# A change to a kernel

A Trainium2 kernel in raw Bass. Each change is traced through the code before it is run; then its result is given, and at the end why.

## The inputs

From the reference program:

~~~python
D_MODEL = 1024
BATCH = 1
SEQ = 512
DEPTH = 1
POOL_WINDOWS = (2, 4, 8, 16)
POOL_GROUPS = len(POOL_WINDOWS)
POOL_WIDTH = D_MODEL // 2
POOL_GW = POOL_WIDTH // POOL_GROUPS
N_HEADS = 16
HEAD_DIM = 64
N_KV_GROUPS = 2
HPG = N_HEADS // N_KV_GROUPS
NSA_WIDTH = N_HEADS * HEAD_DIM
KV_WIDTH = N_KV_GROUPS * HEAD_DIM
CMP_LEN = 32
CMP_STRIDE = 16
CMP_HIDDEN = 256
SEL_BLOCK = 64
N_SEL = 16
WINDOW = 512
Q_BLOCK = 64
SEL_BONUS = 1e4
NEG_INF = -1e30
ROPE_THETA = 10000.0
D_FF = 4 * D_MODEL
RMS_EPS = 1e-6
IN_SIZES = (POOL_WIDTH, NSA_WIDTH, KV_WIDTH, KV_WIDTH, KV_WIDTH, KV_WIDTH, KV_WIDTH, KV_WIDTH, 3 * N_HEADS, 2 * D_MODEL)
N_IN = sum(IN_SIZES)
IN_SPLITS = tuple(int(v) for v in np.cumsum(IN_SIZES)[:-1])
N_FOX_HEADS = 8
N_SB_HEADS = 8
FOX_WIDTH = N_FOX_HEADS * HEAD_DIM
SB_WIDTH = N_SB_HEADS * HEAD_DIM
N_GROUPS = 4
EXPERTS_PER_GROUP = 4
N_EXPERTS = N_GROUPS * EXPERTS_PER_GROUP
TOP_K_EXPERTS = 2
D_FF_EXPERT = D_MODEL // 2
Q_BLOCK_2 = 128
N_MOD = 6
def setup_inputs(seed=0):
    out = dict(first_inputs(seed))
    for name, value in second_inputs(seed + 1).items():
        if name != "x":
            out[name + "_2"] = value
    return out
def setup_inputs(seed=0):
    import zlib
    import numpy as np
    out = dict(_drawn_inputs(seed))
    spreads = {}
    factors = {'pe_k': 8.0,
     'pe_v': 2.815,
     'ada_b_2': 3.143,
     'norm1_g_2': 8.0,
     'b_forget_2': 8.0,
     'norm2_g_2': 4.841,
     'router_group_b_2': 64.0,
     'router_expert_b_2': 8.0,
     'final_g_2': 7.649}
    for name, (base, spread) in spreads.items():
        noise = np.random.default_rng([zlib.crc32(name.encode()), seed]).standard_normal(out[name].shape)
        drawn = base * np.exp(spread * noise) if base else spread * noise
        out[name] = jnp.asarray(drawn.astype(out[name].dtype))
    for name, factor in factors.items():
        out[name] = (out[name] * factor).astype(out[name].dtype)
    return out
~~~

## The kernel

This version passes the check below. Parts that the changes do not touch are left out, as marked.

~~~python
from contextlib import ExitStack
import numpy as np
import concourse.bass as bass
from concourse import mybir
F32 = mybir.dt.float32
F32R = mybir.dt.float32r
BF16 = mybir.dt.bfloat16
I32 = mybir.dt.int32
U32 = mybir.dt.uint32
ALU = mybir.AluOpType
ACT = mybir.ActivationFunctionType
AX = mybir.AxisListType.X
S = 512
# ... lines 14 to 32 left out
    def up(self, *keys):
        self.n += self.step
        for k in keys:
            self.at[k] = self.n
        return self.sem, self.step
# ... lines 38 to 68 left out
def flat(a):
    return a.rearrange("p a b -> p (a b)")
def hif(ap):
    return ap.bitcast(F32)
# ... lines 73 to 122 left out
def build_program(nc, t, ctx):
    def sb(name, shape, dt=F32):
        return ctx.enter_context(nc.sbuf_tensor(name, shape, dt))
# ... lines 126 to 131 left out
    RH = sb("RH", [128, 2, 8, S], F32R)
    with nc.sbuf_tensor("RA", [128, 2, 8, S], F32R) as RA:
        pass
    RAW2 = sb("RAW2", [128, 8, 1024])
    RAW = sb("RAW", [128, NRAW, 1024])
    X = sb("X", [128, 8, S])
# ... lines 138 to 144 stand in the diff
    identf = sb("identf", [128, 128])
    rotT = sb("rotT", [128, 128])
    onesf = sb("onesf", [128, 128])
    sltm = sb("sltm", [128, 128])
    identb = sb("identb", [128, 128], BF16)
    maskb = sb("maskb", [128, 128], BF16)
    maskt = sb("maskt", [128, 128], BF16)
    trib = sb("trib", [128, 128], BF16)
    onesb = sb("onesb", [128, 128], BF16)
    vecs = sb("vecs", [128, 64])
    modt = sb("modt", [128, 48])
    gsc = sb("gsc", [128, 32])
    small = sb("small", [128, 64])
# ... lines 158 to 163 stand in the diff
    POS = sb("POS", [128, 8], U32)
    SRC = sb("SRC", [128, 16], U32)
    SLOTS = sb("SLOTS", [128, NUNIT, 2], U32)
    EXI = sb("EXI", [1, 8], I32)
    SLOT1 = sb("SLOT1", [128, 1], U32)
    SLOT23 = sb("SLOT23", [128, 2], U32)
    ps = Psum([ctx.enter_context(nc.psum_tensor(f"ps{i}", [128, 512], F32))[:, :] for i in range(8)])
    P = mark("pe_done")
    HI = mark("act_weights_hi")
    A = mark("act_done")
    LOV = mark("dve_weights_lo")
    V = mark("dve_done")
# ... lines 176 to 178 left out
    LD = {n: mark(f"landed_{n}", 16) for n in (
        "vecs", "onesf", "identf", "rotT", "tab", "sltm", "maskb", "maskz", "maskt", "pe2", "mcb", "cw2",
# ... lines 181 to 198 left out
    raws += [flat(M[:, 2 * j:2 * j + 2, :]) for j in range(4)] + [flat(PC[:, 2:4, :]), TB[:, 2, 0:1024]]
    NWIDE = NRAW + 14
    raws += [PB[:, 0, 0:1024], PB[:, 1, 0:1024], TB[:, 0, 0:1024], TB[:, 1, 0:1024]]
    NADA = len(raws) - NWIDE
    WCS = [NRAW + j for j in (0, 1, 4, 5, 6, 10, 12)] + [len(raws)]
    raws += [flat(PC[:, 0:2, :])]
    ring_of = {"w_c": 2, "ada": 1}
    before = [sum(p[0] not in ring_of for p in plan[:n]) for n in range(moe0 + 1)]
# ... lines 207 to 251 left out
    def hi_half(act, n):
# ... lines 253 to 255 left out
        act.activation(RS[:, spl[n], 0, :], raws[slot[n]], ACT.Copy).then_inc(*HI.up(n))
    def lo_half(eng, n, mark):
        s = spl[n]
        eng.wait_ge(*HI(n))
        if n == GATES:
            r, h = (a.rearrange("p (k c) -> p k c", c=128) for a in (raws[slot[n]], RS[:, s, 0, :]))
            eng.tensor_tensor(h[:, :, 64:112], r[:, :, 0:48], hif(h[:, :, 0:48]), ALU.subtract).then_inc(*mark.up(n))
            return
        eng.tensor_tensor(RS[:, s, 1, :], raws[slot[n]], hif(RS[:, s, 0, :]), ALU.subtract).then_inc(*mark.up(n))
# ... lines 265 to 280 left out
    ROOTS, SHIFTS = RH[0:96, 0, 6, :], flat(RA[0:96, 1, 6:8, :])
# ... lines 282 to 284 left out
    PN = [[PB[:, 0, :], PB[:, 1, :]], [TB[:, 2, :], flat(M[:, 4:7, :])[:, 0:1280]]]
    F2 = PB[:, 0, 0:1024].rearrange("p (g n) -> p g n", g=2)
    FP = (PB[:, 1, 0:992], TB[:, 0, 0:992])
    CW2 = TB[:, 2, 0:384].rearrange("p (c n) -> p c n", c=2)
    CTB = TB[:, 2, 384:508]
    MCB = RAW2[:, 2, 0:128]
# ... lines 291 to 296 stand in the diff
    gts = GTS.rearrange("p (i h b) -> p i h b", i=4, b=3)
    mcb = MCB.rearrange("p (i n) -> p i n", i=4)
    UU, UA, UB, UC = PB[:, 0, 0:512], PB[:, 0, 512:1024], PB[:, 1, 0:512], PB[:, 1, 512:1024]
    WP, ICT = TB[:, 0, 0:512], TB[:, 1, 0:64]
    CA = small[:, 8:16]
    ACC = [flat(M[:, 2 * j:2 * j + 2, :]) for j in range(4)] + [flat(PC[:, 2 * j:2 * j + 2, :]) for j in range(2)]
    MROW = [TAB[:, 0, :], TAB[:, 1, :], VV[:, 0, :]]
    MT = flat(VBK[:, :, :])[0:48, 0:128]
    ADB = RT[:, 512:560]
    QP = PC
    KP = [M[:, k, :] for k in range(4)] + [RAW2[:, 2 + k // 2, 512 * (k % 2):512 * (k % 2) + 512] for k in range(4)]
    VA = [VV[:, 0, :], VV[:, 1, :], TAB[:, 0, :], TAB[:, 1, :]]
    IB = [[M[:, 3, 384:512], M[:, 2, 256:512], M[:, 3, 0:384], M[:, 7, :]],
          [M[:, 1, 384:512], M[:, 2, 0:256], M[:, 1, 0:384], M[:, 0, :]]]
    FAW, FAS = TB[:, 2, 0:256], M[:, 7, :]
    RW, RK, IO = flat(VBK[:, :, :])[:, 0:256], flat(KCZ[:, :, :])[:, 0:96], flat(VBK[:, :, :])[:, 256:384]
    SUM4 = RK[:, 64:84]
    G2, GF, G2B = flat(TAB[:, :, :]), flat(VV[:, :, :]), flat(TMP[:, 2:4, :])
    SH, SHB = flat(VV[:, :, :]), flat(PC[:, 0:2, :])
    RD, RBW = KCZ[0:32, 3, 0:32], PE2[:, 0:20]
# ... lines 317 to 319 left out
    XIN1 = flat(VV[:, :, :])
    HROWS = [PB[:, 0, 0:1024], PB[:, 1, 0:1024], TB[:, 0, 0:1024], TB[:, 1, 0:1024]]
    XIN, YOUT = [PB[:, 0, 0:1024], PB[:, 1, 0:1024]], [TB[:, 0, 0:1024], TB[:, 1, 0:1024]]
    XH = [RH[:, :, 0:2, :], RH[:, :, 2:4, :]]
    AH = [RH[:, :, 4, :], RH[:, :, 5, :]]
    GU = [PC[:, 0, :], PC[:, 1, :]]
# ... lines 326 to 328 left out
    IO4 = IO.unsqueeze(1).broadcast_to([128, 4, 128])
    PICKT = flat(VBK[:, :, :])
    OX = [[flat(PC[:, 0:2, :]), flat(PC[:, 2:4, :])], [flat(TMP[:, 0:2, :]), flat(TMP[:, 2:4, :])],
          [PB[:, 0, 0:1024], PB[:, 1, 0:1024]], [TB[:, 0, 0:1024], TB[:, 1, 0:1024]]]
    down14 = [raws[slot[IDX["w_down", (14, c)]]] for c in range(4)]
    OB = [down14[0:2], [flat(TMP[:, 0:2, :]), flat(TMP[:, 2:4, :])], down14[2:4], [PB[:, 0, 0:1024], PB[:, 1, 0:1024]]]
# ... lines 335 to 339 left out
    for name, w in (("gm", 4), ("gh", 16), ("gm2", 4), ("em", 64), ("es", 16), ("m1", 4), ("o1", 16), ("m1b", 4),
                    ("e2", 16), ("m2", 4), ("o2", 16), ("m2b", 4), ("o12", 16), ("oe0", 64), ("oe1", 64), ("rank", 80), ("xe", 16),
                    ("xa", 16), ("xi", 16), ("base", 16), ("vl", 64), ("pos", 8), ("ej", 8), ("cj", 112), ("mm", 64), ("gx", 16),
                    ("gs", 4), ("ex", 4), ("no0", 4), ("r0", 4), ("no1", 4), ("r1", 4), ("tk", 4), ("s0", 4), ("s1", 4), ("r15", 4), ("w15", 4), ("w15b", 4), ("no2", 4)):
# ... lines 344 to 347 left out
    CMP_STEPS = {"soft": {20: 2, 25: 3}, "scores": {11: 0, 13: 1, 17: 2, 22: 3},
                 "turn": {12: 0, 14: 1, 18: 2, 23: 3}, "back": {15: 0, 17: 1, 21: 2, 26: 3}}
    def compressed(slot, **steps):
        for name in ("back", "turn", "soft", "scores"):
            if name in steps and slot in CMP_STEPS[name]:
                steps[name](CMP_STEPS[name][slot])
# ... lines 354 to 360 left out
    def tensor(pe):
# ... lines 362 to 472 left out
        def row_sums(key, acc, banks=ALL8):
            b = take(key, banks)
            for i in range(4):
                last = pe.matmul(b[:, i:i + 1], acc[:, 128 * i:128 * i + 128], onesf[:, 0:1], start=True, stop=True)
            last.then_inc(*P.up(key))
        def spread_sums(key, acc, banks=ALL8):
            pe.matmul(take(key, banks), onesf[:, :], acc, start=True, stop=True).then_inc(*P.up(key))
        def spread(key, ready, col, banks=ALL8):
            b = take(key, banks)
            pe.wait_ge(*V(ready))
            for i in range(4):
                last = pe.matmul(b[:, 128 * i:128 * i + 128], NR[:, col + i:col + i + 1].broadcast_to([128, 128]),
# ... lines 485 to 503 left out
        def first_sums():
            pe.wait_ge(*LD["onesf"](0))
# ... lines 506 to 510 left out
        def compress_in():
# ... lines 512 to 514 left out
            for c in range(4):
# ... lines 516 to 518 left out
                for q in range(4):
                    lp = 4 * c + q
                    for kv in range(2):
                        last = pe.matmul(b[64 * kv:64 * kv + 62, 0:256], FP[kv][:, lp * 62:lp * 62 + 62],
                                         raws[slot[ns[kv]]][:, q * 256:q * 256 + 256], start=(lp == 0), stop=(lp == 15),
                                         skip_group_check=True)
# ... lines 525 to 529 left out
        def compress_out():
            b = take(("ck", 0), B67)
# ... lines 532 to 535 left out
            last.then_inc(*P.up(("ck", 0)))
            b = take(("ck", 1), B67)
# ... lines 538 to 541 left out
            last.then_inc(*P.up(("ck", 1)))
        def compress_rot():
            b = take(("ckr", 0), B67)
            pe.wait_ge(*V(("ev", ("ck", 0))))
            pe.matmul(b[:, 0:62], rotT[:, :], T0, start=True, stop=True).then_inc(*P.up(("ckr", 0)))
        def cmp_scores(Q):
# ... lines 548 to 551 left out
            for a in range(2):
                for p in range(2):
                    j = 2 * a + p
                    last = pe.matmul(b[32 * j:32 * j + 32, :], KCZ[:, 2 * g + p, :], X[:, 2 * Q + a, :], start=True,
# ... lines 556 to 562 left out
        def cmp_back(Q):
            W = SCW[Q % 2]
            b = take(("cb", Q), B67 if Q < 1 else (6,) if Q == 1 else RB)
            pe.wait_ge(*V(("cw", Q)))
            transposes(b, [(b[:, 128 * i:128 * i + 128], W[:, 128 * i:128 * i + 128]) for i in range(4)], ("cb", Q))
        def ring(n):
            return RB6 if n < 3 else RB
        def nsa_scores(s):
            pr, br = s // 2, s % 2
            if br == 0:
                pe.wait_ge(*V(("q", pr)))
            if s < 2:
                pe.wait_ge(*A(("k", 8 + br)))
            for i in (3, 2, 0, 1):
                x, o = NBK[i]
                w = 128 * (i + 1)
                for a in range(2):
                    b = ps["ns", s, a, x] if o else take(("ns", s, a, x), ring(s))
                    h = slice(64 * a, 64 * a + 64)
                    pe.matmul(b[:, o:o + w], X[h, pr, 128 * i:128 * i + 128], Kd[h, br, (pr // 4 + a) % 2, 0:w], start=True,
# ... lines 583 to 593 left out
                                            PN[s % 2][a][:, c:c + 128], identf[:, :])
                    if j != 1:
                        last.then_inc(*P.up(("ntp", s, a, x)))
        def nsa_values(s):
            pr, br = s // 2, s % 2
# ... lines 599 to 608 stand in the diff
            for j in range(4):
                x, _ = TPX[j]
                for a in range(2):
                    if j < 3:
                        pe.wait_ge(*freed(("ntp", s, a, x)))
                    last = pe.matmul(b[64 * a:64 * a + 64, 128 * j:512],
                                     VV[:, br, 128 * j + 64 * (pr // 4):128 * j + 64 * (pr // 4) + 64],
                                     TB[:, a, PACK[j]:PACK[j] + 512 - 128 * j], start=False, stop=False,
                                     skip_group_check=True)
            last.then_inc(*P.up(("npv", s)))
        def gates():
# ... lines 620 to 623 left out
            for k in range(8):
                pe.matmul(b[0:112, :], RS[:, s, 0, 128 * k:128 * k + 112], RH[:, 0, k, :], start=(k == 0), stop=(k == 7),
                          skip_group_check=True)
                last = pe.matmul(b[0:48, :], RS[:, s, 0, 128 * k:128 * k + 48], RH[:, 1, k, :], start=False, stop=(k == 7),
                                 skip_group_check=True)
# ... lines 629 to 634 left out
        for i, u in enumerate(QKV):
# ... lines 636 to 656 left out
            compressed(i, scores=cmp_scores, turn=cmp_turn, back=cmp_back)
        fin(QKV[14])
        for n in range(18):
# ... lines 660 to 670 left out
            compressed(15 + n, scores=cmp_scores, turn=cmp_turn, back=cmp_back)
# ... lines 672 to 695 left out
        def modulation(J):
            b = take(("ada", J), (7,))
            pe.wait_ge(*V(("ada", 16 * J + 15)))
            for c in range(4):
                last = pe.matmul(b[32 * c:32 * c + 1, :], onesf[:, 0:1],
                                 ACC[2 * J + c // 2][:, 512 * (c % 2):512 * (c % 2) + 512], start=True, stop=True,
                                 skip_group_check=True)
# ... lines 703 to 723 left out
        def forget(ks):
            for k in ks:
                pe.wait_ge(*V(("ev", ("w_ff2", 24 + k))))
                last = pe.matmul(ps["fa"][32 * (k % 4):32 * (k % 4) + 32, :], FAW[:, 32 * k:32 * k + 32], X[:, k, :],
                                 start=(k < 4), stop=(k >= 4), skip_group_check=True)
            last.then_inc(*P.up("fa"))
        b = take(("rms", 4), RB)
        for j, (ready, acc) in enumerate(((V(("sq4", 6)), SQ2), (A(("sq4a", 7)), TMP[:, 3, :]))):
            pe.wait_ge(*ready)
            for i in range(4):
                last = pe.matmul(b[:, i:i + 1], acc[:, 128 * i:128 * i + 128], onesf[:, 0:1], start=(i == j == 0),
                                 stop=(j == 1), skip_group_check=True)
# ... lines 736 to 755 left out
        def pair_scores(n):
# ... lines 757 to 759 left out
            for both in ((3, 2), (0, 1)):
                for i in both:
                    x, o = NBK[i]
                    for a in range(2):
                        b = ps["pk", n, a, x] if o else take(("pk", n, a, x), RB)
                        h = slice(64 * a, 64 * a + 64)
                        pe.matmul(b[:, o:o + 128 * (i + 1)], QP[h, p, 128 * i:128 * i + 128], KP[n][h, 0:128 * (i + 1)],
                                  start=True, stop=False, skip_group_check=True)
                for i in both:
                    x, o = NBK[i]
                    for a in range(2):
                        last = pe.matmul(ps["pk", n, a, x][:, o + 128 * i:o + 128 * i + 128], identb[:, :],
                                         (maskb if n < 4 else maskt)[:, :], start=False, stop=True,
                                         skip_group_check=True)
# ... lines 774 to 789 left out
        def pair_values(n):
            b = take(("po", n), (7,))
            pe.wait_ge(*V(("ev", ("w2_va" if n < 4 else "w2_vb", 3))))
            for j in range(4):
                x, _ = TPX[j]
                for a in range(2):
# ... lines 796 to 798 left out
                    last = pe.matmul(b[64 * a:64 * a + 64, 128 * j:512], VA[j][:, h:h + 64],
                                     TB[:, a, PACK[j]:PACK[j] + 512 - 128 * j], start=(j == 0), stop=(j == 3),
                                     skip_group_check=True)
# ... lines 802 to 862 left out
        pe.matmul(b[:, 0:32], onesf[0:32, :], RD, start=True, stop=True).then_inc(*P.up("bias_rows"))
# ... lines 864 to 866 left out
        def token_rows(i, hf, bank):
            b = take(("hr", i, hf), (bank,))
            pe.wait_ge(*A(("xg", 4 * hf + 3)))
            for k in range(4):
                pe.matmul(b[:, 128 * k:128 * k + 128], M[:, 4 * hf + k, 128 * i:128 * i + 128], identf[:, :], start=(k == 0),
                          stop=False, is_transpose=True, skip_group_check=True)
        def shifted_rows(i, hf):
# ... lines 874 to 876 left out
            pe.matmul(ps["hr", i, hf][:, :], ROOTS[:, 128 * i:128 * i + 128], SHIFTS[:, 512 * hf:512 * hf + 512], start=False, stop=True,
                      skip_group_check=True).then_inc(*P.up(("hr", i, hf)))
        b = take("logits", (7,))
        pe.wait_ge(*G("rwg"))
        for k in range(8):
            pe.wait_ge(*V(("ev", ("w2_out", k))))
            last = pe.matmul(b[32 * (k % 4):32 * (k % 4) + 32, :], RW[:, 32 * k:32 * k + 32], X[:, k, :], start=(k < 4),
                             stop=(k >= 4), skip_group_check=True)
        last.then_inc(*P.up("logits"))
        b = take(("rms", 5), (4,))
        for i in range(4):
            if i % 2 == 0:
                pe.wait_ge(*V(("sq5", 7, i // 2)))
            last = pe.matmul(b[:, i:i + 1], RST[:, 128 * i:128 * i + 128], onesf[:, 0:1], start=True, stop=True)
# ... lines 891 to 901 left out
        for i in range(4):
            last = pe.matmul(b[0:96, 128 * i:128 * i + 128], hif(STACKS)[:, 96 * i:96 * i + 96], identf[:, :], start=True, stop=True)
# ... lines 904 to 917 left out
        for i in range(4):
            for ii in range(i + 1):
                pe.matmul(b[:, 16 * i:16 * i + 16], trib[:, :] if ii == i else onesb[:, :],
                          MB[:, 16 * ii:16 * ii + 16], start=(ii == 0 and i == 0), stop=False, skip_group_check=True)
        for ii in range(4):
            last = pe.matmul(b[:, 64:80], onesb[:, :], MB[:, 16 * ii:16 * ii + 16], start=False, stop=(ii == 3),
                             skip_group_check=True)
# ... lines 925 to 928 left out
        def slot_list(key, *us):
            b = take(key, (7,))
            for c, u in enumerate(us):
                pe.wait_ge(*V(("pick", u)))
                for i in range(4):
                    for x in range(2):
                        last = pe.matmul(b[:, c:c + 1], PICKL[u % 2][:, i, :], TKB[:, 2 * i + x:2 * i + x + 1],
                                         start=(c == i == x == 0), stop=(i == 3 and x == 1), skip_group_check=True)
            last.then_inc(*P.up(key))
        def first_rows():
            for hf in range(2):
# ... lines 940 to 944 left out
                for i in range(4):
# ... lines 946 to 948 left out
                    for k in range(4):
                        c = 512 * hf + 128 * k
                        last = pe.matmul(b[:, 128 * k:128 * k + 128], HROWS[i][:, c:c + 128], PICK[0][i],
                                         start=(i == k == 0), stop=(i == 3), skip_group_check=True)
# ... lines 953 to 964 left out
        def up(u, name, bi):
            d = XH[u % 2]
            b = take((name, u), (bi,))
            for c in range(4):
                if u == 0 and name == "w_up":
                    if c == 2:
                        slot_list("list23", 2, 3)
                        prep(1)
                n = IDX[name, (u, c)]
                s = spl[n]
                pe.wait_ge(*HI(n))
                for kk in range(2):
                    k = 2 * c + kk
                    if k in (0, 4) and name == "w_gate":
                        pe.wait_ge(*V(("xh", u, k // 4)))
                    xh, xlo = (d[:, x, k // 4, 128 * (k % 4):128 * (k % 4) + 128] for x in (0, 1))
                    wh, wl = (RS[:, s, x, 512 * kk:512 * kk + 512] for x in (0, 1))
                    pe.matmul(b[:, :], xh, wh, start=(k == 0), stop=False)
                    pe.matmul(b[:, :], xlo, wh, start=False, stop=False)
                    if kk == 0:
                        pe.wait_ge(*lo(n))
                    last = pe.matmul(b[:, :], xh, wl, start=False, stop=(k == 7))
                last.then_inc(*P.up(("fed", n), (name, u)))
# ... lines 988 to 1043 left out
        def residual(i, hf):
            b = take(("z", i, hf), (((0, 1), (2, 7), (3, 4), (5, 6))[i][hf],))
            for k in range(4):
                pe.matmul(b[:, 128 * k:128 * k + 128], X[:, 4 * hf + k, 128 * i:128 * i + 128], identf[:, :], start=(k == 0),
                          stop=False, is_transpose=True, skip_group_check=True)
        experts(0, 16)
        for i in range(4):
            for hf in range(2):
# ... lines 1052 to 1055 left out
                pe.matmul(ps["z", i, hf][:, :], PICKT[:, 128 * i:128 * i + 128], YOUT[1][:, 512 * hf:512 * hf + 512],
                          start=False, stop=True, skip_group_check=True).then_inc(*P.up(("z", i, hf)))
# ... lines 1058 to 1065 left out
    def scalar(act):
        def evict(key, out, func=ACT.Copy, rows=slice(0, 128), cols=slice(0, 512), also=(), **kw):
            act.wait_ge(*P(key))
            act.activation(out, ps[key][rows, cols], func, **kw).then_inc(*A.up(("ev", key), *also))
# ... lines 1070 to 1080 left out
        act.activation(small[:, 24:25], small[:, 1:2], ACT.Copy).then_inc(*A.up("table"))
        act.wait_ge(*LD["vecs"](0))
        for k in range(8):
            if k % 2 == 0:
                act.wait_ge(*XL[k // 2](0))
            act.activation(RH[:, 0, k, :], X[:, k, :], ACT.Copy, scale=GM_VECS(VG_MIX, k)).then_inc(*A.up(("h", k)))
            if k in (1, 7):
                hi_half(act, k // 7)
        def rope_turn(u):
# ... lines 1090 to 1092 left out
            for r in range(0, 128, 32):
                f = r ^ 32
                act.activation(TMP[r:r + 32, 2 + u % 2, :], ps["w_qkv", u][f:f + 32, :], ACT.Copy,
                               scale=(0.125 if u < 8 else 1.0) * (1 if r & 32 else -1)).then_inc(
                    *A.up(("turned_halves", u), ("ev", ("w_qkv", u))))
        def fin(u):
            if u is not None and u < 10:
                rope_turn(u)
            if pend[0] in (12, 13):
                evict(("vt", pend[0]), VV[:, pend[0] - 12, :])
            elif pend[0] in (8, 9):
                act.wait_ge(*V(("k", pend[0])))
                for p in range(2):
                    act.activation(Kd[64 * p:64 * p + 64, pend[0] - 8, 1, :], Kd[64 - 64 * p:128 - 64 * p, pend[0] - 8, 0, :],
                                   ACT.Copy).then_inc(*A.up(("k", pend[0])))
            pend[0] = u
            if u == 14:
                act.wait_ge(*P(("w_qkv", 14)))
                act.activation(TMP[0:48, 2, :], ps["w_qkv", 14][64:112, :], ACT.Copy).then_inc(*A.up("glo"))
                act.wait_ge(*V(("ev", ("w_qkv", 14))))
                act.activation(TMP[0:48, 0, :], TMP[0:48, 0, :], ACT.Sigmoid).then_inc(*A.up(("gsig", 14)))
        def cmp_scores(Q):
            if Q >= 2:
                act.wait_ge(*P(("ct", Q - 2)))
            evict(("cs", Q), SCQ[Q % 2])
        def cmp_turn(Q):
            W = SCW[Q % 2]
            act.wait_ge(*V(("cmax", Q)))
            act.activation(W, W, ACT.Exp).then_inc(*A.up(("cexp", Q)))
# ... lines 1122 to 1128 stand in the diff
                    pd = PN[n % 2][a][:, OFF[i]:OFF[i] + 128 * (i + 1)]
                    mx, sm = (stat[:, x, 2 * (n % 2) + a, i:i + 1] for x in (0, 1))
                    act.wait_ge(*V(("nmx", n, a, i)))
                    act.activation(pd, pd, ACT.Exp, bias=mx, scale=-1.0, accum_out=sm).then_inc(*A.up(("nex", n, a, i)))
        def nsa_scale(n, a):
            act.wait_ge(*V(("nwt", n, a)))
            pd = PN[n % 2][a][:, OFF[3]:OFF[3] + 512]
            act.activation(pd, pd, ACT.Copy, scale=stat[:, 2, 2 * (n % 2) + a, 3:4]).then_inc(*A.up(("npt", n, a)))
# ... lines 1137 to 1140 left out
        for i, u in enumerate(QKV):
# ... lines 1142 to 1156 left out
            elif i == 3:
                evict(("rmsb", 1), RST)
            for f in FIN.get(i, ()):
                fin(f)
            if i == 7:
                act.wait_ge(*V("scz2"))
                for kv in range(2):
                    r = slice(64 * kv, 64 * kv + 62)
                    evict("ch", HID[r, :], ACT.Gelu_apprx_tanh, r, slice(0, 256), ["hid"])
# ... lines 1166 to 1171 left out
            compressed(i, scores=cmp_scores, turn=cmp_turn, back=cmp_back)
        for n in range(18):
# ... lines 1174 to 1179 left out
            for a in range(2):
                if 1 <= n <= 16:
                    evict(("ntp", n - 1, a, 2), TB[:, a, 1024:1280], cols=slice(0, 256))
                if 0 < n < 16:
                    nsa_scale(n, a)
                if a == 0 and n >= 3 and n % 2 == 1:
                    k = n // 2 - 1
                    act.wait_ge(*P(("npv", n - 2)))
                    act.activation(RA[:, 0, k, :], ps["o", k], ACT.Copy).then_inc(*A.up(("oh", k)))
            if n in LATE:
                hi_half(act, LATE[n])
            compressed(15 + n, scores=cmp_scores, turn=cmp_turn, back=cmp_back)
# ... lines 1192 to 1194 left out
        act.wait_ge(*P(("npv", 15)))
        act.dma_start(WP, t["w_pool"]).then_inc(*LD["wp"].up(0))
        act.dma_start(ICT, t["ict"]).then_inc(*LD["ict"].up(0))
        def scaled_y(u):
            evict(("yp", u), PC[:, u, :], scale=GM_VECS(V_PS, u))
# ... lines 1200 to 1212 left out
        for u in range(4):
            act.wait_ge(*A(("ev", ("yp", u))))
            act.activation(RA[:, 0, u, :], PC[:, u, :], ACT.Copy).then_inc(*A.up(("yh", u)))
        def merged_hi(k, tag):
            act.wait_ge(*G((tag + "sum", k)))
            act.activation(RH[:, 0, k, :], M[:, k, :], ACT.Copy).then_inc(*A.up((tag, k)))
# ... lines 1219 to 1229 left out
        for m in range(8):
# ... lines 1231 to 1241 left out
            act.activation(RA[:, 0, m, :], X[:, m, :], ACT.Copy, scale=GM_VECS(VG_MLP, m)).then_inc(*A.up(("ha", m)))
        act.dma_start(ADB, t["adab"]).then_inc(*LD["adab"].up(0))
        act.activation(CA, vecs[:, V_C:V_C + 8], ACT.Sigmoid).then_inc(*A.up("ca"))
        for f in range(4):
            for m in range(8):
# ... lines 1247 to 1264 left out
                act.activation(RH[:, 0, m, :], TMP[:, 2 + i, :], ACT.Copy).then_inc(*A.up(("fh", 8 * f + m)))
# ... lines 1266 to 1298 left out
        for k in range(8):
# ... lines 1300 to 1302 left out
            if k == 2:
                evict("fa", FAS)
            elif k == 5:
                spread_root(("rms", 3))
        def projected(name, u, out, **kw):
            splits_act(act, IDX[name, u])
            evict((name, u), out, **kw)
# ... lines 1310 to 1325 left out
        def pair_scale(n):
            for a in range(2):
                act.wait_ge(*V(("prc", n, a)))
                pd = PN[n % 2][a][:, OFP[3]:OFP[3] + 512]
                act.activation(pd, pd, ACT.Copy, scale=stat[:, 2, 2 * (n % 2) + a, 3:4]).then_inc(*A.up(("ppt", n, a)))
        def pair_narrow(n):
            for a in range(2):
                evict(("ptp", n, a, 2), TB[:, a, 1024:1280], cols=slice(0, 256))
        def pair_done(n):
            act.wait_ge(*P(("ppv", n)))
            act.activation(RA[:, 0, n, :], ps["po", n], ACT.Copy).then_inc(*A.up(("poh", n)))
# ... lines 1337 to 1341 left out
        evict(("w2_fa", 0), TMP[0:8, 0, :], ACT.Identity, slice(0, 8), bias=small[0:8, 27:28], also=["fy"])
# ... lines 1343 to 1348 left out
        evict(("w2_qa", 3), QP[:, 3, :], scale=0.125)
# ... lines 1350 to 1353 left out
        evict(("w2_ka", 2), KP[2])
# ... lines 1355 to 1357 left out
        evict(("w2_ka", 3), KP[3])
# ... lines 1359 to 1362 left out
        evict(("w2_qb", 0), QP[:, 0, :], scale=0.125)
# ... lines 1364 to 1372 left out
        evict(("w2_qb", 2), QP[:, 2, :], scale=0.125)
# ... lines 1374 to 1383 left out
        evict(("w2_kb", 2), KP[6])
        splits_act(act, IDX["w2_kb", 3])
        pair_weights(5)
        evict(("w2_kb", 3), KP[7])
# ... lines 1388 to 1434 left out
        one_row = lambda a: a.rearrange("(o n) -> o n", o=1).broadcast_to([128, 1024])
        for m in range(8):
# ... lines 1437 to 1439 left out
            elif m == 6:
                act.wait_ge(*G("sh"))
                act.activation(SH[0:96], SH[0:96], ACT.Copy, scale=1.0 / 32).then_inc(*A.up("sh_part"))
                act.wait_ge(*A("sh_part"))
                act.activation(SHIFTS, SH[0:96], ACT.Copy).then_inc(*A.up("shifts"))
# ... lines 1445 to 1453 left out
            act.activation(M[:, m, :], X[:, m, :], ACT.Copy, scale=gsc[:, 8 + m:9 + m]).then_inc(*A.up(("xg", m)))
# ... lines 1455 to 1461 left out
        evict("logits", TMP[:, 0, :])
        root(("rms", 5), 0)
        act.wait_ge(*A(("ev", ("rms", 5))))
        act.activation(STACK[:, :, 0:3:2, :], NR[:, 0:4].unsqueeze(2).unsqueeze(3).broadcast_to([128, 4, 2, 32]), ACT.Copy).then_inc(
            *A.up("stack"))
        evict("roots", ROOTS, rows=slice(0, 96))
        act.wait_ge(*V(("rr", ("rms", 5))))
        for hf in range(2):
            for i in range(4):
                evict(("hr", i, hf), HROWS[i][:, 512 * hf:512 * hf + 512], scale=NRQ[:, i:i + 1], also=[("row", i, hf)])
# ... lines 1472 to 1475 left out
        def rows_hi(u, hf):
            act.wait_ge(*P(("xt", u, hf)))
            act.activation(XH[u % 2][:, 0, hf, :], ps["xt", u, hf], ACT.Copy).then_inc(*A.up(("xh", u, hf)))
# ... lines 1479 to 1494 left out
        def turned(u):
# ... lines 1496 to 1498 left out
            act.activation(AH[u % 2][:, 0, :], ps["at", u], ACT.Copy).then_inc(*A.up(("ah", u)))
        def experts(u0, u1):
            prep(u0)
            for u in range(u0, u1):
# ... lines 1503 to 1507 left out
                evict(("w_gate", u), GU[u % 2], ACT.Silu)
# ... lines 1509 to 1517 left out
                if u == 9:
                    evict("pick_t", PICKT)
# ... lines 1520 to 1528 left out
        def share(i):
            act.wait_ge(*GAT[i](1))
            act.activation(OB[i][0], OB[i][0], ACT.Copy, scale=WK[:, 0, i:i + 1]).then_inc(*A.up(("y0", i)))
# ... lines 1532 to 1540 left out
    def vector(dve):
        def tt(out, a, b, op, *keys):
            dve.tensor_tensor(out, a, b, op).then_inc(*V.up(*keys))
        def after(*keys):
            for k in keys:
                dve.wait_ge(*V(k))
# ... lines 1547 to 1556 left out
        dve.memset(small[:, 3:4], EPS * EPS).then_inc(*V.up("eps2"))
        for k in range(8):
            dve.wait_ge(*A(("h", k)))
            dve.scalar_tensor_tensor(RH[:, 1, k, :], X[:, k, :], GM_VECS(VG_MIX, k), hif(RH[:, 0, k, :]), ALU.mult,
                                     ALU.subtract).then_inc(*V.up(("h", k)))
            if k == 1:
                lo_half(dve, 0, LOV)
        lo_half(dve, 1, LOV)
        dve.memset(KCZ[:, :, :], 0.0).then_inc(*V.up("kcz0"))
        dve.memset(VBK[:, :, :], 0.0).then_inc(*V.up("vbk0"))
        def rope_first(u):
            j = u % 2
            if u == 8:
                for x in range(2):
                    tt(TAB[:, x, :], TAB[:, x, :], RST, ALU.mult, "tabr")
                after("tabr")
            dve.wait_ge(*P(("w_qkv", u)))
            if u == 8:
# ... lines 1575 to 1577 left out
            dve.scalar_tensor_tensor(TMP[:, j, :], ps["w_qkv", u], 0.125 if u < 8 else 1.0, TAB[:, 0, :], ALU.mult,
# ... lines 1579 to 1642 left out
        def compress_turn():
            after("scz2")
            dve.wait_ge(*P("ht"))
            dve.tensor_copy(HTF, ps["ht"][:, 0:256]).then_inc(*V.up(("ev", "ht")))
        def compress_out():
# ... lines 1648 to 1659 stand in the diff
            tt(T1, ps["ckr", 0][:, 0:62], CTB[:, 62:124], ALU.mult, ("ev", ("ckr", 0)))
            tt(T0, T0, CTB[:, 0:62], ALU.mult, "t0")
            after("t0")
            for g in range(2):
                for p in range(2):
                    h = slice(64 * p, 64 * p + 64)
                    tt(KCZ[h, 2 * g + p, 0:31], T0[h, 31 * g:31 * g + 31], T1[h, 31 * g:31 * g + 31], ALU.add, "kcz")
        def cmp_turn(Q):
# ... lines 1668 to 1675 left out
            for i in range(4):
                tt(W4[:, i], B4[:, i], mcb[:, i, :].unsqueeze(1).broadcast_to([128, 4, 32]), ALU.add, ("ev", ("ct", Q)))
# ... lines 1678 to 1682 left out
            tt(W3, W3, SM.unsqueeze(2).broadcast_to([128, 16, 32]), ALU.subtract, ("cmax", Q))
        def cmp_soft(Q):
# ... lines 1685 to 1696 left out
            tt(W3, W3, SR.unsqueeze(2).broadcast_to([128, 16, 32]), ALU.mult, ("cw", Q))
        def out_lo(key, k, hi):
            dve.wait_ge(*hi)
            tt(RA[:, 1, k, :], ps[key], hif(RA[:, 0, k, :]), ALU.subtract, ("ev", key))
        def nsa_shift(n):
            if n == 0:
                dve.wait_ge(*LD["maskz"](0))
                dve.wait_ge(*P(("ck", 1)))
# ... lines 1705 to 1715 left out
        def nsa_weight(n, a):
            pr, br = n // 2, n % 2
# ... lines 1718 to 1721 left out
            tt(rc, rc, gts[:, :, 2 * pr + a, 1 + br], ALU.mult, ("nwt", n, a))
        def nsa_out(n, a, x):
            key = ("ntp", n, a, x)
            dve.wait_ge(*P(key))
            dve.tensor_copy(TB[:, a, 512 * x:512 * x + 512], ps[key]).then_inc(*V.up(("ev", key)))
# ... lines 1727 to 1738 left out
        for i, u in enumerate(QKV):
# ... lines 1740 to 1752 left out
            if i == 2:
                row_root(("rms", 1))
                dve.memset(PB[:, 1, :], 0.0).then_inc(*V.up("scz"))
                dve.memset(TB[:, 1, 0:1024], 0.0).then_inc(*V.up("scz2"))
# ... lines 1757 to 1768 left out
                after(("q", 5))
                rope_first(7)
            compressed(i, turn=cmp_turn, soft=cmp_soft)
        fin(QKV[14], 1, first=False)
        for n in range(18):
# ... lines 1774 to 1782 stand in the diff
            elif n == 16:
                scaled_gate("w_gb", 1)
            if 1 <= n <= 16:
                nsa_out(n - 1, 0, 0)
                nsa_out(n - 1, 0, 1)
                nsa_out(n - 1, 1, 0)
            if 0 < n < 16:
                nsa_weight(n, 1)
            if 1 <= n <= 16:
                nsa_out(n - 1, 1, 1)
            if n >= 3 and n % 2 == 1:
                k = n // 2 - 1
                out_lo(("o", k), k, A(("oh", k)))
            compressed(15 + n, turn=cmp_turn, soft=cmp_soft)
            if n == 17:
                scaled_gate("w_gb", 2)
        def merge_first(key, gate, m, tag):
            dve.wait_ge(*A(("sg", gate, m)))
            dve.wait_ge(*P(key))
            tt(M[:, m, :], TMP[:, m % 4, :], ps[key], ALU.mult, ("ev", key), (tag + "a", m))
        def merge_second(key, gate, m, tag):
            dve.wait_ge(*A(("sg", gate, m)))
            dve.wait_ge(*P(key))
            tt(TMP[:, m % 4, :], TMP[:, m % 4, :], ps[key], ALU.mult, ("ev", key), (tag + "b", m))
        def pooled(u):
# ... lines 1808 to 1825 left out
            tt(UC, src, UU, ALU.subtract, ("uc", u))
# ... lines 1827 to 1837 left out
        for u in range(4):
            dve.wait_ge(*A(("yh", u)))
            tt(RA[:, 1, u, :], PC[:, u, :], hif(RA[:, 0, u, :]), ALU.subtract, ("ya", u))
        def merged_lo(k, tag):
            if k % 2 == 0:
                dve.wait_ge(*A((tag, k)))
                tt(RH[:, 1, k, :], M[:, k, :], hif(RH[:, 0, k, :]), ALU.subtract, (tag, k))
# ... lines 1845 to 1871 left out
        for m in range(8):
# ... lines 1873 to 1879 left out
            dve.scalar_tensor_tensor(RA[:, 1, m, :], X[:, m, :], GM_VECS(VG_MLP, m), hif(RA[:, 0, m, :]), ALU.mult,
                                     ALU.subtract).then_inc(*V.up(("ha", m)))
# ... lines 1882 to 1902 left out
        for f in range(4):
            for m in range(8):
# ... lines 1905 to 1918 left out
                if i == 0:
                    dve.wait_ge(*A(("fh", x)))
                    tt(RH[:, 1, m, :], TMP[:, 2, :], hif(RH[:, 0, m, :]), ALU.subtract, ("ft", x))
# ... lines 1922 to 1939 left out
            for m in range(8):
# ... lines 1941 to 1947 left out
                if f == 3 and m == 3:
                    dve.wait_ge(*LD["rw"](0))
                    after("ggs")
                    tt(FAW.rearrange("p (k n) -> p k n", k=8), RW.rearrange("p (k n) -> p k n", k=8),
                       gsc[:, 16:24].unsqueeze(2).broadcast_to([128, 8, 32]), ALU.mult, "faw")
# ... lines 1953 to 1956 left out
        def h2_lo(k):
            dve.wait_ge(*A(("h2", k)))
            dve.scalar_tensor_tensor(RH[:, 1, k, :], TMP[:, k % 4, :], modt[:, k:k + 1], hif(RH[:, 0, k, :]), ALU.add,
                                     ALU.subtract).then_inc(*V.up(("h2", k)))
# ... lines 1961 to 2004 left out
        def pair_left(n):
            for i in (3, 2, 0, 1):
                x, o = NBK[i]
                w = 128 * (i + 1)
                for a in range(2):
# ... lines 2010 to 2012 left out
                    dve.tensor_tensor_scan(IB[a][i][:, ::-1], ps["pk", n, a, x][:, o:o + w][:, ::-1],
                                           small[:, 2:3].broadcast_to([128, w]), 1.0, ALU.mult, ALU.add).then_inc(
                        *V.up(("plf", n, a, i), ("ev", ("pk", n, a, x))))
        def pair_out(n, a, x):
            key = ("ptp", n, a, x)
            dve.wait_ge(*P(key))
            dve.tensor_copy(TB[:, a, 512 * x:512 * x + 512], ps[key]).then_inc(*V.up(("ev", key)))
# ... lines 2020 to 2030 left out
                dve.tensor_copy(VA[i], ps[name, i]).then_inc(*V.up(("ev", (name, i))))
# ... lines 2032 to 2129 left out
        tt(STACK[:, :, 1, :], NR[:, 0:4].unsqueeze(2).broadcast_to([128, 4, 32]), hif(STACK)[:, :, 0, :], ALU.subtract, "stack")
# ... lines 2131 to 2133 left out
        tt(LG4, ps["logits_t"][:, 0:80].rearrange("p (i n) -> p i n", i=4), NRQ.unsqueeze(2).broadcast_to([128, 4, 20]), ALU.mult,
           ("ev", "logits_t"))
        after(("ev", "logits_t"))
        tt(LG4, LG4, RBW.unsqueeze(1).broadcast_to([128, 4, 20]), ALU.add, "logits_biased")
# ... lines 2138 to 2165 left out
        def b3(a, n):
            return a.unsqueeze(2).broadcast_to([128, 4, n])
# ... lines 2168 to 2376 left out
    def gpsimd(pool):
        def tt(out, a, b, op, *keys):
            pool.tensor_tensor(out, a, b, op).then_inc(*G.up(*keys))
# ... lines 2380 to 2548 left out
        pool.dma_start(flat(SLOTS[:, :, :]), t["tab_slots"].rearrange("(p u) c -> p (u c)", p=128)).then_inc(*SLOT.up("all"))
        pool.wait_ge(*SLOT("all"))
        def load_x(u):
            pool.wait_ge(*P(("xt", u - 2, 1)))
            pool.indirect_dma_start(XIN[u % 2], None, t["hs"], bass.IndirectOffsetOnAxis(ap=SLOTS[:, u, 0:1], axis=0),
                                    bounds_check=S - 1, oob_is_err=False).then_inc(*(XS if u < 16 else XE)[u % 2].up(u))
        def store(u):
            pool.wait_ge(*V(("y", u)))
            pool.indirect_dma_start(t["ys"], bass.IndirectOffsetOnAxis(ap=SLOTS[:, u, 1:2], axis=0), YOUT[u % 2], None,
                                    bounds_check=2 * S - 1, oob_is_err=False).then_inc(*(YS if u < 16 else YE)[u % 2].up(u))
        def clear_last():
# ... lines 2560 to 2562 left out
            pool.indirect_dma_start(t["ys"], bass.IndirectOffsetOnAxis(ap=SLOTS[:, 15, 1:2], axis=0), XIN1, None,
                                    bounds_check=2 * S - 1, oob_is_err=False).then_inc(*ZERO.up("all"))
# ... lines 2565 to 2599 left out
    def sync(sp):
# ... lines 2601 to 2659 left out
        def forget_rows(n):
            for a in range(2):
# ... lines 2662 to 2664 left out
                sp.dma_start(TMP[:, f, :], t["nf"][2 * n + a:2 * n + a + 1, :].broadcast_to([128, 512])).then_inc(
                    *LD[f"fb{f}"].up(n))
        for n in range(first_ff, moe0):
            loads(plan[n][:2])
            if plan[n][:2] == ("w_ff1", 31):
# ... lines 2670 to 2672 left out
                sp.dma_start(t["tab_slots"].rearrange("(p u) c -> p (u c)", p=128), flat(SLOTS[:, :, :])).then_inc(
# ... lines 2674 to 2685 left out
        for n in range(moe0, always):
            loads(plan[n][:2])
            if plan[n][:2] == ("w_gate", (5, 0)):
                sp.wait_ge(*ZERO("all"))
                sp.dma_start(GF, t["final_g"].rearrange("(o n) -> o n", o=1).broadcast_to([128, 1024])).then_inc(
# ... lines 2691 to 2796 left out
def layout(i):
# ... lines 2798 to 2802 left out
    ck = [np.asarray(i[n])[0].reshape(4, 4, 128, 256).transpose(0, 2, 1, 3).reshape(4, 128, 1024)
# ... lines 2804 to 2869 left out
~~~

## The check

Each version is built for the chip and then run in the instruction-level simulator with its race detector on. The run must end, and the outputs must be finite and agree with the reference within bounds. A version can fail by a data race, a semaphore race, a deadlock, NaN or inf, wrong values, a read of memory that it has not written, or a refusal by the build. The simulator fills memory that was never written with NaN and refuses most reads of bytes that still belong to an earlier tile.

## Change 1, to the kernel above

~~~diff
--- before.py
+++ after.py
@@ -138,7 +138,11 @@
     M = sb("M", [128, 8, S])
     PB = sb("PB", [128, 2, 1280])
     TB = sb("TB", [128, 3, 1280])
+    with nc.sbuf_tensor("PCR", [128, 4, S], F32R) as PCR:
+        pass
     PC = sb("PC", [128, 4, S])
+    with nc.sbuf_tensor("TABR", [128, 2, S], F32R) as TABR:
+        pass
     TAB = sb("TAB", [128, 2, S])
     VV = sb("VV", [128, 2, S])
     TMP = sb("TMP", [128, 4, S])
@@ -158,6 +162,8 @@
     RT = sb("RT", [128, 704])
     PE2 = sb("PE2", [128, 32])
     KCZ = sb("KCZ", [128, 4, 32])
+    with nc.sbuf_tensor("VBKR", [128, 4, 128], F32R) as VBKR:
+        pass
     VBK = sb("VBK", [128, 4, 128])
     stat = sb("stat", [128, 3, 4, 4])
     MB = sb("MB", [128, 80], BF16)
@@ -291,6 +297,9 @@
     HID, HTF = TB[:, 1, 0:256], TB[:, 1, 256:512]
     HT = [TB[:, 1, 256:512].rearrange("p (c n) -> p c n", c=2)[:, :, 64 * kv:64 * kv + 62] for kv in range(2)]
     T0, T1 = TB[:, 1, 512:574], TB[:, 1, 576:638]
+    VRAW = TB[0:31, 1, 640:768]
+    VBL, VBL0 = (a[:, 1, :].rearrange("p (x n) -> p x n", x=4) for a in (TABR, TAB))
+    CPH, CPL = ([PCR[:, 2 * (Q % 2) + x, :] for Q in range(4)] for x in range(2))
     SCQ = [RAW2[:, 3, 0:512], RAW2[:, 3, 512:1024]]
     SCW = [RAW2[:, 7, 0:512], RAW2[:, 7, 512:1024]]
     SCS = [RAW2[:, 2, 128:160], RAW2[:, 2, 160:192]]
@@ -599,10 +608,13 @@
             if br == 0:
                 b = take(("o", pr), (7,))
                 if pr == 0:
-                    pe.wait_ge(*V("vbk"))
-                pe.wait_ge(*A(("ev", ("cb", pr // 2))))
-                pe.matmul(b[:, :], VBK[:, 2 * (pr // 4) + pr % 2, :], PC[:, pr // 2, :], start=True, stop=False,
-                          skip_group_check=True)
+                    pe.wait_ge(*V("vbl"))
+                pe.wait_ge(*V(("ev", ("cb", pr // 2))))
+                vh, vl = (v[:, 2 * (pr // 4) + pr % 2, :] for v in (VBKR, VBL))
+                ph, pl = CPH[pr // 2], CPL[pr // 2]
+                pe.matmul(b[:, :], vh, ph, start=True, stop=False, skip_group_check=True)
+                pe.matmul(b[:, :], vh, pl, start=False, stop=False, skip_group_check=True)
+                pe.matmul(b[:, :], vl, ph, start=False, stop=False, skip_group_check=True)
             if s < 2:
                 pe.wait_ge(*A(("ev", ("vt", 12 + br))))
             b = ps["o", pr]
@@ -1122,7 +1134,10 @@
         def cmp_back(Q):
             if Q == 0:
                 act.wait_ge(*G("masks"))
-            evict(("cb", Q), PC[:, Q, :])
+            elif Q >= 2:
+                act.wait_ge(*P(("npv", 4 * Q - 6)))
+            act.wait_ge(*P(("cb", Q)))
+            act.activation(CPH[Q], ps["cb", Q], ACT.Copy).then_inc(*A.up(("cbh", Q)))
         def nsa_weights(n):
             for a in range(2):
                 for i in (3, 2, 0, 1):
@@ -1648,12 +1663,25 @@
             dve.wait_ge(*P(("ck", 0)))
             dve.tensor_copy(T0, ps["ck", 0][:, 0:62]).then_inc(*V.up(("ev", ("ck", 0))))
             dve.wait_ge(*P(("ck", 1)))
+            dve.tensor_copy(VRAW, ps["ck", 1][0:31, 0:128]).then_inc(*V.up("vraw"))
             for g in range(2):
                 for a in range(2):
                     for z in range(2):
                         r0 = 64 * a + 32 * z
-                        dve.tensor_copy(VBK[r0:r0 + 31, 2 * g + a, 64 * z:64 * z + 64],
+                        dve.tensor_copy(VBKR[r0:r0 + 31, 2 * g + a, 64 * z:64 * z + 64],
                                         ps["ck", 1][0:31, 64 * g:64 * g + 64]).then_inc(*V.up("vbk", ("ev", ("ck", 1))))
+        def compressed_values_lo():
+            dve.memset(VBL0, 0.0).then_inc(*V.up("vbl0"))
+            after("vbl0")
+            for g in range(2):
+                for a in range(2):
+                    for z in range(2):
+                        r0 = 64 * a + 32 * z
+                        tt(VBL[r0:r0 + 31, 2 * g + a, 64 * z:64 * z + 64], VRAW[:, 64 * g:64 * g + 64],
+                           hif(VBKR[0:31, 2 * g, 0:64]), ALU.subtract, "vbl")
+        def cmp_back(Q):
+            dve.wait_ge(*A(("cbh", Q)))
+            tt(CPL[Q], ps["cb", Q], hif(CPH[Q]), ALU.subtract, ("ev", ("cb", Q)))
         def compress_rot():
             dve.wait_ge(*LD["ctb"](0))
             dve.wait_ge(*P(("ckr", 0)))
@@ -1774,9 +1802,12 @@
             if 0 < n < 16:
                 if n > 1:
                     nsa_shift(n)
+                    compressed(14 + n, back=cmp_back)
                 else:
                     cmp_soft(1)
                     fin(None)
+                    compressed_values_lo()
+                    cmp_back(0)
                 nsa_weight(n, 0)
                 if n == 1:
                     scaled_gate("w_gb", 0)
~~~

### Trace

1. Hunks in order.
 - Allocation: `PCR`, `TABR`, `VBKR` (F32R) are opened and closed right before `PC`, `TAB`, `VBK` of equal shape, so each pair shares bytes. No growth.
 - Names: `VRAW` = `TB[0:31, 1, 640:768]`; `VBL`/`VBL0` = the second row of `TABR`/`TAB` as [128, 4, 128]; `CPH[Q]`, `CPL[Q]` = `PCR` rows 2(Q%2) and 2(Q%2)+1.
 - PE `nsa_values`: one fp32 matmul becomes three F32R ones; its waits become `V("vbl")` and `V(("ev", ("cb", ..)))`.
 - ACT `cmp_back`: writes `CPH[Q]`, marks `cbh`, and for Q>=2 waits on `npv` 4Q-6.
 - DVE: `VRAW` copy, `VBKR` copies, new `compressed_values_lo` and `cmp_back`.
 - DVE loop: the new calls at n=1, and `compressed(14 + n, back=cmp_back)` for n=2..15.

2. Aliases: `RA` is already opened and closed before tensors placed on its bytes, so a closed tensor's handle is in use. `PCR` is 4*512*4 = 8192 bytes per partition, the same as `PC`; `TABR` is 4096 as `TAB`; `VBKR` is 2048 as `VBK`. Each is followed at once by its partner, so a stack allocation gives equal addresses and no third tensor shares them.

3. Are the F32R operands legal and fully written? `VBKR` copies cover rows r0..r0+30 of a 64-column half; the rest comes from `dve.memset(VBK[:, :, :], 0.0)`. `VBL` has `memset(VBL0, 0.0)` under it. Zero is the same in both types. The nonzero parts go through F32R outputs, from ACT or DVE. Both operands of each new matmul are F32R, with K=128, M=128, N=512 and one 2 KiB bank. A builder rule on zeros memset as float32 is not printed, and the Trainium skill does not say.

4. Is the arithmetic right? The product (vh+vl)(ph+pl) keeps three terms and drops only lo*lo. For g=1, a=1, z=1: r0=96, output `VBL[96:127, 3, 64:128]`, inputs `VRAW[:, 64:128]` and `VBKR[0:31, 2, 0:64]`. The latter is the g=1, a=0, z=0 copy, the same high value. Both SBUF inputs start at partition 0, so the quadrant hazard in the Trainium skill's VectorE page does not arise. First matmul `start=True`, the next two `start=False`, then the value matmuls with `start=False`: one group in bank 7.

5. DVE read after write: a same-engine result needs a semaphore. `VRAW` and `VBKR` are written earlier with increments on the one mark V; `after("vbl0")` waits for a later count of that mark, so it covers them and the memset. `cmp_back` reads `CPH[Q]` after `dve.wait_ge(*A(("cbh", Q)))`. No stale scalar or tail remains.

6. Who else touches `VRAW`'s bytes? The `scz2` memset at i=2 comes first. `HID`, `HTF`, `T0`, `T1` end at column 638. The next writer shown is `nsa_out(0, 1, 1)`, columns 512 to 1023, later in DVE's n=1 than `compressed_values_lo`. ACT's `ntp` eviction takes 1024:1280. Disjoint.

7. Is `TAB[:, 1, :]` free at DVE n=1? `TAB` belongs to the rope units u<10. `rope_first` is on DVE, and `fin(QKV[14], 1, first=False)` and `fin(None)` precede the memset. The engine of the multiply by the second table is in left-out lines. The `q` marks for PE sit on V, so its end is ordered by DVE's own count as far as shown. Later users (`VA`, `MROW`, `G2`) belong to the second block.

8. `CPH`/`CPL` reuse. Q=0 takes PC rows 0 and 1, Q=1 rows 2 and 3, Q=2 rows 0 and 1, Q=3 rows 2 and 3. Readers of Q=0 are pr 0 and 1, that is s=0 and 2; Q=2 waits for `npv` 4*2-6=2, the last reader. Q=3 waits for `npv` 6, which is pr=3, the last reader of Q=1. DVE's `CPL` write follows `cbh`, so inherits the wait. Reuse is closed.

9. Rows 2 and 3 are now written at n=2 and n=3 rather than n=6 and n=11. `flat(PC[:, 2:4, :])` is raw slot NRAW+12, also in `WCS`. Could a weight still sit there? The w_c reads end before `ck`, long before. The neighbouring wide slots, `M[:, 4:7]` and `TB[:, 2]`, are already `PN` for n=1, so a wide slot live at n=2 would clash with those for most indices. The exact plan is left out.

10. Schedule of the backs. ACT: slot 15+n gives Q=0 at n=0, Q=1 at n=2, Q=2 at n=6, Q=3 at n=11. DVE: explicit Q=0 at n=1; 14+n = 17, 21, 26 gives n=3, 7, 12. Every Q appears once. First consumers are s=0, 4, 8, 12; `nsa_out(s)` runs in DVE iteration s+1 = 1, 5, 9, 13, after its back. ACT at n=6 waits for `npv` 2, while ACT at n=5 already waits for `npv` 3. At n=11 it waits for `npv` 6 and has passed 9.

11. The bank is held longer: can PE starve? `cb` 1 takes bank 6 at the end of PE n=2 and is freed by DVE n=3, after `nsa_shift(3)`, which needs `nsa_scores(3)` on `ring(3)` = RB. If those six takes reach bank 6, PE waits on DVE and DVE on PE. The same applies to `cs` 2, taken right after `cb` 1 in slot 17. The picking rule of `take`, the `cs` banks and RB itself are left out. If it takes the longest-held bank, bank 6 comes last and the score takes may miss it; the later transposes are consumed after `cmp_back(1)`. Q=2 at n=6/7 has the same form: only takes before shift(7) matter. This stays a risk, not a shown cycle.

12. Ownership: `ev cb` moves from A to V. The PE reader's wait moved with it, and DVE's mark follows ACT's read through `cbh`, so freeing on V covers both readers and keeps ACT and DVE off the bank at the same time. `freed` is left out; units already free on either mark.

13. Weighing: data, reuse, operand types and zero regions close. The riskiest new access is the write of `CPH[2]` over row 0, closed by `act.wait_ge(*P(("npv", 4 * Q - 6)))`. The open point is the later release of `cb` 1's bank, which could hang through unseen bank choice; the forecast is a pass, with deadlock the second candidate.

Verdict before the run: it passes the check (chance of passing: 69 in 100).

### Result

The version read memory that it had not written, or went out of bounds.

~~~text
RuntimeError: Attempt to read data for sbuf tensor VBKR (id: 37) accessed memory that's potentially conflicting with
  - VBK (line 125, 
~~~

## Trying a fix

The message says that a read through `VBKR` met bytes still held by `VBK`; it is cut inside the entry for `VBK`, so the reader and byte range are missing. `dve.memset(VBK[:, :, :], 0.0)` gives all 2048 bytes per partition to `VBK`. The eight copies into `VBKR` take back rows r0 to r0+30 in one 64-column half each. The other half, and rows 31, 63, 95 and 127, stay with `VBK`, yet the new first matmul reads `VBKR` whole. Changing the operand to `VBKR` without moving its zeros set this off. `VBL` has the same slip through `VBL0`. Both zero fills must be written through the F32R tensors. Column 31 of `KCZ`, zeroed and outside the `0:31` writes, supplies zeros through an ordinary F32R copy, so no float32 memset feeds a matmul.

~~~diff
--- before.py
+++ after.py
@@ -299,5 +299,5 @@
     T0, T1 = TB[:, 1, 512:574], TB[:, 1, 576:638]
     VRAW = TB[0:31, 1, 640:768]
-    VBL, VBL0 = (a[:, 1, :].rearrange("p (x n) -> p x n", x=4) for a in (TABR, TAB))
+    VBL = TABR[:, 1, :].rearrange("p (x n) -> p x n", x=4)
     CPH, CPL = ([PCR[:, 2 * (Q % 2) + x, :] for Q in range(4)] for x in range(2))
     SCQ = [RAW2[:, 3, 0:512], RAW2[:, 3, 512:1024]]
@@ -1579,5 +1579,6 @@
         lo_half(dve, 1, LOV)
         dve.memset(KCZ[:, :, :], 0.0).then_inc(*V.up("kcz0"))
-        dve.memset(VBK[:, :, :], 0.0).then_inc(*V.up("vbk0"))
+        after("kcz0")
+        dve.tensor_copy(VBKR[:, :, :], KCZ[:, :, 31:32].broadcast_to([128, 4, 128])).then_inc(*V.up("vbk0"))
         def rope_first(u):
             j = u % 2
@@ -1672,5 +1673,5 @@
                                         ps["ck", 1][0:31, 64 * g:64 * g + 64]).then_inc(*V.up("vbk", ("ev", ("ck", 1))))
         def compressed_values_lo():
-            dve.memset(VBL0, 0.0).then_inc(*V.up("vbl0"))
+            dve.tensor_copy(VBL, KCZ[:, :, 31:32].broadcast_to([128, 4, 128])).then_inc(*V.up("vbl0"))
             after("vbl0")
             for g in range(2):
~~~

Every byte of `VBKR` and of `VBL` is now written through its own tensor before a matmul reads it, and `CPH` and `CPL` were already written whole. The marks keep their order and count; `after("kcz0")` orders the zero source. New risks are the broadcast copy and any unseen use of `KCZ` column 31. The later release of bank 6, or a table reader still using `TAB`, could show behind the first fault. A pass is the likelier outcome. Chance of passing: 77 in 100.

The patched version deadlocked.

~~~text
DeadlockException: Deadlock detected!
simulate(): machine quiescent with 49 timeline(s) still parked — deadlock:
  core 0 I-11403: parked on DeviceAcquire { device: Engine { engine: Activation, component: WAIT_STAGE }, role: OTHER, parts: DeviceParts { mask: 65535, mode: 0 } }
  core 0 I-11403: parked on SemWait { wait: SyncWait { sync_type: semaphore, id: 104, ant_name: Some("dve_done"), wait_mode: sem_ge_imm, wait_value: Some(195), wait_reg: None }, receive_overhead_ns: 8 }
  core 0 I-11405: parked on DeviceAcquire { device: Engine { engine: Activation, component: WAIT_STAGE }, role: OTHER, parts: DeviceParts { mask: 65535, mode: 0 } }
  core 0 I-11407: parked on DeviceAcquire { device: Engine { engine: Activation, component: WAIT_STAGE }, role: OTHER, parts: DeviceParts { mask: 65535, mode: 0 } }
[cut]
~~~

### A second try, on top of the first

The conflict between `VBKR` and `VBK` is gone and a deadlock that it hid now shows. ACT's I-11403 waits for `dve_done` 195; 11405 and 11407 only queue behind it. The list is cut before PE and DVE, and 195 cannot be mapped through left-out lines. The likely cycle is the one trace step 11 raised. PE takes bank 6 for `cb` 1 at the end of n=2, and then `cs` 2 or a `ring(3)` take likely wants that bank. Its release is now DVE's `cmp_back(1)`, placed after `nsa_shift(3)`, which needs the scores PE has not issued; ACT waits for that shift. The call `compressed(14 + n, back=cmp_back)` set below `nsa_shift(n)` set it off. The release must come before the shift; swapping the calls also covers Q=2 and Q=3.

~~~diff
--- before.py
+++ after.py
@@ -1803,6 +1803,6 @@
             if 0 < n < 16:
                 if n > 1:
+                    compressed(14 + n, back=cmp_back)
                     nsa_shift(n)
-                    compressed(14 + n, back=cmp_back)
                 else:
                     cmp_soft(1)
~~~

DVE now frees the banks of `cb` 1, 2 and 3 before it waits for scores 3, 7 and 12. Its wait `cbh` needs only work of earlier iterations, so it closes no new cycle on printed lines. No count or space changes. The risk is that value 195 belongs to an earlier point, such as the release of `cb` 0 at n=1, or that a race follows; a pass still looks likelier. Chance of passing: 73 in 100.

The patched version passed the check.

The ownership conflict and the deadlock are gone, with all three products kept; the patched version was not run on a chip. The fill changes no value; the swap cures the hang, though the bank cycle was guessed and its Q=2, Q=3 part was not tested alone. The shift now waits on `cbh`. "The other half" undercounts: each block leaves 64 whole rows. "No float32 memset feeds a matmul" is false: `KCZ[:, 2 * g + p, :]` does.

## Why change 1 failed

The check refuses most reads of bytes that another tensor still owns, and a partial write through the new handle moves only the bytes that it names. Before the change the zeros, the copies and the matmul all used `VBK`, so one tensor owned the whole operand.

The hang has its own rule: an engine that releases a bank must not first wait for work that cannot go on until that bank is free. Before the change `evict(("cb", Q), PC[:, Q, :])` released it on ACT in slot 17, ahead of ACT's n=3 work. The change gave the release to DVE, behind the next shift. That bank 6 closed the cycle rests on left-out lines; the runs show only that moving the release ahead of the shift ends the hang.

Only the checker objects to the ownership fault. The Trainium skill's SBUF page describes an operand as a start address with steps and counts, with no owner, and the memset precedes the awaited `vbl` count on V. A chip would read zeros (not run).

The trace in hindsight. Step 3 went wrong. It asked whether the operands are "fully written" and answered with "Zero is the same in both types". That compares bit patterns, whereas the check also asks under which tensor the bytes were written. Set beside the stated rule on bytes of an earlier tile, and the full-width `v[:, 2 * (pr // 4) + pr % 2, :]`, its own facts gave the failure before the run.

Step 2 leaned on `RA` as a precedent for a closed handle. That shows that such a handle may be used, not that a write through one name serves a read through the other. Printed `RA` writes such as `RA[:, 0, k, :]` and `RA[:, 1, k, :]` fill whole rows under `RA` itself.

Step 11 raised a hang of this kind, which the first refusal hid, and rightly called it unproven without `take` and RB. Its hopeful case, that bank 6 comes last and the score takes miss it, did not count the take of `cs` 2, which it had named itself. The patched version, in which the releases precede the shifts, ran to its end.

Step 13 counted the data and operand types as closed and called the write of `CPH[2]` the riskiest new access. It named deadlock as second candidate and still forecast a pass.

To carry over. When a change lays a second tensor handle over the same bytes, for another dtype or for any other reason, check for every read through the new handle that each byte, the zero padding included, was last written through that same handle. When a change moves a bank's release to another engine or to a later point, check that nothing the releasing engine waits for first is itself held up until the bank is free.
